# Transformer-style block: gated feed-forward, pooling and convolution mixer, second feed-forward

A Trainium2 kernel in raw Bass for eight cores, and a series of changes to it. Each change is traced through the code, then its result is given.

Each of eight cores takes half of one sequence and handles it as two groups of 1024 tokens, the first with a 32-token halo. The feed-forward layers run in three chunks: `seven` forms each two-by-two block product from seven matrix products in PSUM, and the Scalar and Vector engines combine the banks into tiles such as those of `UTA` or `UTB`. `P.op` is given the buffers an operation reads and writes, and operations are emitted with `wait_ge` calls ahead of them. Small steps wait in queues such as `each`, `late` and `bg`; `seven` pops one entry of `each` after every step, so those steps fall between the matrix products. In the first group's first layer the norm statistics come late: steps that need them are kept in `F.hold` until `go` computes the statistics and puts them at the front of `each`.

## The inputs

The reference program's inputs, by name, type and shape, before any split over the cores:

~~~text
x: float32 [4, 4096, 2048]
ffn1_norm: float32 [1, 2048]
ffn1_w_in: float32 [1, 2048, 11264]
ffn1_w_out: float32 [1, 5632, 2048]
mix_norm: float32 [1, 2048]
w_in: float32 [1, 2048, 7168]
b_in: float32 [1, 7168]
pool_w_grp: float32 [1, 4, 256, 256]
pool_scale: float32 [1, 1024]
pool_w_proj: float32 [1, 1024, 2048]
conv_dw: float32 [1, 31, 1024]
conv_b: float32 [1, 1024]
conv_ln_g: float32 [1, 1024]
conv_ln_b: float32 [1, 1024]
conv_w_proj: float32 [1, 1024, 2048]
w_out: float32 [1, 2048, 2048]
ffn2_norm: float32 [1, 2048]
ffn2_w_in: float32 [1, 2048, 11264]
ffn2_w_out: float32 [1, 5632, 2048]
final_norm: float32 [2048]
~~~

## The kernel

This version passes the check below. Parts that the changes do not touch are left out, as marked.

~~~python
from collections import deque
from contextlib import ExitStack
import numpy as np
import concourse.bass as bass
import concourse.mybir as mybir
from concourse.bass_utils import run_bass_kernel_spmd
F32 = mybir.dt.float32
BF16 = mybir.dt.bfloat16
F16 = mybir.dt.float16
AF = mybir.ActivationFunctionType
ALU = mybir.AluOpType
D = 2048
DFF = 5632
NKD = D // 128
HK = NKD // 2
SEQ = 4096
BATCH = 4
HALO = 32
TB = 1024
TA = TB + HALO
CHUNKS = (7, 7, 8)
CBASE = (0, 14, 28)
POOLW = 1024
CONVW = 1024
KCONV = 31
INW = POOLW + 2 * CONVW + 2 * D
EPS = 1e-6
NBANK = 8
NRAW = 3
PE, ACT, DVE, POOL, SP = "tensor", "scalar", "vector", "gpsimd", "sync"
ENGS = (PE, ACT, DVE, POOL, SP)
# ... lines 32 to 34 left out
C_NF = C_N3 + NKD
C_BIN = C_NF + NKD
C_PSC = C_BIN + INW // 128
C_CVB = C_PSC + 8
C_LNG = C_CVB + 8
C_LNB = C_LNG + 8
C_CVK = C_LNB + 8
C_EPS = C_CVK + 8 * KCONV
C_MASK = C_EPS + 1
C_INVC = C_MASK + 1
NCST = C_INVC + 4 * 16
# ... lines 46 to 57 left out
BIGB = 172544
class Buf:
    __slots__ = ("name", "w", "r", "alias")
    def __init__(self, name):
        self.name = name
        self.w = None
        self.r = []
        self.alias = ()
class Prog:
# ... lines 67 to 75 left out
    def newsem(self, key):
        self.sems[key] = self.stack.enter_context(self.nc.semaphore("s_" + str(key)))
        self.cnt[key] = 0
        return key
# ... lines 80 to 114 left out
        def emit(e, waits=waits, fn=fn, sem=sem, incval=incval):
            for k, v in waits:
                e.wait_ge(sems[k], v)
            fn(e).then_inc(sem, incval)
# ... lines 119 to 128 left out
        def emit(e, waits=waits):
            for k, v in waits:
                e.wait_ge(sems[k], v)
# ... lines 132 to 138 left out
                def body(e, lst=lst):
                    for f in lst:
                        f(e)
# ... lines 142 to 144 left out
    def __init__(self, ap, bufs):
        self.ap, self.bufs = ap, bufs
# ... lines 147 to 158 left out
    def fits(self, key):
        size = 2 if key[0].startswith("ffn") else 1
        lo = self.pos + (self.pos % size)
        old = self.ends[self.freed - 1] if self.freed else 0
        return lo + size - old <= 2 * NRAW, lo, size
# ... lines 164 to 181 left out
    def pump(self):
        if self.plan is None:
            return
        while len(self.units) < len(self.plan) and self.fits(self.plan[len(self.units)])[0]:
            self.send(self.plan[len(self.units)])
# ... lines 187 to 196 left out
    def release(self, k=1):
        self.freed += k
        self.pump()
def emit_program(nc, st, dr, plan):
    P = Prog(nc, st)
    def sb(name, shape, dt):
        return st.enter_context(nc.sbuf_tensor(name, shape, dt))
    BIG = sb("BIG", [128, BIGB // 4], F32)
    CST = sb("CST", [128, NCST], F32)
    ONES = sb("ONES", [128, 128], F32)
    RS = [sb("RSA", [128, TA], F32), sb("RSB", [128, TB], F32)]
    LNT = sb("LNT", [128, TB], F32)
    UH = sb("UH", [128, 8, 16], F32)
    raw = sb("raw", [128, 4096 * NRAW], F16)
    PSUM = st.enter_context(nc.psum_tensor("PSUM", [128, NBANK, 512], F32))
    banks = [PSUM[:, i, :] for i in range(NBANK)]
    marks = []
    def region(name, lo, nbytes):
        assert lo + nbytes <= BIGB, name
        b = Buf(name)
        marks.append((lo, lo + nbytes, b))
        return b
# ... lines 219 to 233 left out
    HA, HB, HC = Half(), Half(), Half()
    HA.i, HA.T, HA.w, HA.np, HA.off = 0, TA, TA // 4, 2, HALO
    HB.i, HB.T, HB.w, HB.np, HB.off = 1, TB, TB // 2, 1, 0
    HC.i, HC.T, HC.w, HC.np, HC.off = 0, TB, TB // 2, 1, 0
    FG = ((0, 2), (2, 4), (4, 6), (6, 7))
    class Forms:
# ... lines 240 to 245 left out
        def rhs(self, f, k, p):
            return self.v[p][:, k, f, :]
        def buf(self, f, k, p):
            return self.b[p][k][(0, 0, 1, 1, 2, 2, 3)[f]]
    HFA = Forms("HFA", XA0, HA.w, 2)
    HIA = Forms("HIA", YA0, HA.w, 2)
    FX = Forms("FX", XB0, HB.w, 1)
    FY = Forms("FY", YB0, HB.w, 1)
# ... lines 254 to 260 left out
        def rows(self):
            return self.t.rearrange("p (m n) w -> p m (n w)", m=2)
    UTA = [Tile4(f"uta{i}", UTA0 + i * 16 * HA.w, HA.w) for i in range(8)]
    UTB = [Tile4(f"utb{i}", UTB0 + i * 16 * HB.w, HB.w) for i in range(4)]
    XTA = [Tile4(f"xta{i}", XA0 + 33792 + i * 16 * HA.w, HA.w) for i in range(4)]
    XTX = [Tile4(f"xtx{i}", XB0 + i * 8192, HB.w) for i in range(7)]
    XTY = Tile4("xty", YB0 + 49152, HB.w)
    class Sums:
        def __init__(self, name, lo):
            self.rs = view(lo, (2, 1024), F16)
            self.es = view(lo + 4096, (2, 1024), F16)
            self.d = view(lo + 8192, (1024,), F16)
            self.b = [region(f"{name}{q}", lo + 4096 * q, 4096 if q < 2 else 2048) for q in range(3)]
    SMA = Sums("sma", SMA0)
    SMB = Sums("smb", SMB0)
    class Temp:
        def __init__(self, name, lo, w):
            self.t = view(lo, (2, w), BF16)
            self.b = region(name, lo, 4 * w)
    THA = Temp("tha", THA0, HA.w)
    THB = Temp("thb", THB0, HB.w)
# ... lines 282 to 289 left out
    TMPC = [Row(f"tmp{i}", o + 2048 * i, 512) for i in range(3)]
    TMPS = [TMPC] + [TMPC + [Row(f"tmpx{S}", lo, 512)] for S, lo in enumerate((XB0 + 54272, YB0 + 53248))]
    o += 3 * 2048
    STG = [Row(f"stg{i}", o + 2048 * i, TB, BF16) for i in range(4)]
    o += 4 * 2048
    ROWP = [Row(f"rowp{i}", o + 8192 * i, TB, F32, 2) for i in range(2)]
    ROWX = [Row(f"rowx{i}", lo, TB, F32, 2) for i, lo in enumerate((XB0 + 50176, CV0))]
    MR = [Row(f"mr{i}", o + 4096 * i, TB) for i in range(4)]
    o += 16384
    UU, PT0, PT1 = [Row(f"uu{i}", o + 4224 * i, HALO + TB) for i in range(3)]
    PT = [PT0, PT1]
    GO = [UU, PT0, PT1]
    assert o + 3 * 4224 <= THB0
    MP = [Row(f"mp{i}", o + 4096 * i, TB) for i in range(2)]
    STGB = STG + [Row(f"stgb{i}", o + 8192 + 2048 * i, TB, BF16) for i in range(2)]
    CG = Row("cg", CV0, HALO + TB)
    CG2 = [Row(f"cg2{i}", lo + 50176, HALO + TB) for i, lo in enumerate((XB0, YB0))]
    CC = Row("cc", CV0 + 4224, TB)
    CNT = Row("cnt", CNT0, TB, BF16)
    LNX = [Row(f"lnx{i}", XB0 + 49152 + 4096 * i, TB) for i in range(2)]
    HPA = view(XA0, (NKD, TA), BF16)
    b_HPA = [region(f"hpa{k}", XA0 + k * TA * 2, TA * 2) for k in range(NKD)]
    HPB = view(YB0 + 16384, (NKD, TB), BF16)
# ... lines 313 to 315 left out
    MXS = [Mix(), Mix()]
# ... lines 317 to 331 left out
    for n, (p, k) in enumerate((p, k) for p in range(2) for k in range(7 + (p == 0))):
        lo = YA0 + 4224 * n if n < 14 else THA0 + 4 * HA.w
        X0[p, k] = view(lo, (2, 528), F32)
        b_X0[p, k] = [region(f"x0{p}_{k}{a}", lo + 2112 * a, 2112) for a in range(2)]
    n = len(marks)
    order = sorted(range(n), key=lambda i: marks[i][0])
    al = [[] for _ in range(n)]
# ... lines 339 to 349 left out
    W = Weights(P, raw, dr, plan, b_stage)
# ... lines 351 to 380 left out
    late4 = deque()
    each = deque()
    def nbank(hold=False):
        i = state["bank"]
        while i in held:
            i = (i + 1) % NBANK
        state["bank"] = (i + 1) % NBANK
        if hold:
            held.add(i)
        return i
    def rot(key, lst):
        i = state[key] % len(lst)
        state[key] += 1
        return lst[i]
    def cst(c):
        return CST[:, c:c + 1]
    def vec(cost, fn, reads, writes):
        state["dve"] = max(state["dve"], state["pe"] - 3.0) + cost
        P.op(DVE, fn, reads=reads, writes=writes)
    def vt(cost, out, in0, in1, op, reads, writes):
        vec(cost, lambda e: e.tensor_tensor(out=out, in0=in0, in1=in1, op=op), reads, writes)
    def vs(cost, out, in0, scalar, in1, op0, op1, reads, writes):
        vec(cost, lambda e: e.scalar_tensor_tensor(out=out, in0=in0, scalar=scalar, in1=in1, op0=op0, op1=op1),
            reads, writes)
    def c1(n):
        return n / 960.0 + 0.16
    def c2(n):
        return n / 1920.0 + 0.1
    def act(out, in_, func, reads, writes, **kw):
        P.op(ACT, lambda e: e.activation(out=out, in_=in_, func=func, **kw), reads=reads, writes=writes)
    def pool_tt(out, in0, in1, op, reads, writes):
        P.op(POOL, lambda e: e.tensor_tensor(out=out, in0=in0, in1=in1, op=op), reads=reads, writes=writes)
    def dma(out, in_, reads, writes, sem):
        P.op(SP, lambda e: e.dma_start(out=out, in_=in_), reads=reads, writes=writes, semkey=sem, incval=16)
    def run_bg():
        while state["dve"] <= state["pe"]:
            for q, gate in ((bg, "bg"), (slow, "slow")):
                if q and state[gate] <= state["pe"]:
                    state["gate"] = gate
                    q.popleft()()
                    break
            else:
                break
    def flush(q):
        while q or timed:
            while q:
                q.popleft()()
            if timed:
                timed.pop(0)[1]()
    def stage():
        if to_stage:
            nm, i = to_stage.popleft()
            q = len(to_stage) % 6
            P.op(POOL, lambda e: e.dma_start(out=dr[nm + "_o16"][i], in_=dr[nm + "_w_out"][i]),
                 writes=[b_stage[nm + "_o16"][i], b_st[q]], semkey=s_st[q], incval=16)
    def later(us, fn):
        timed.append((state["pe"] + us, fn))
        timed.sort(key=lambda x: x[0])
    def idle(us):
        state[state["gate"]] = max(state["dve"], state["pe"]) + us
    def run_timed(key=None):
        while timed and (timed[0][0] <= state["pe"] or key in pending):
            timed.pop(0)[1]()
        while deferred and deferred[0][0] not in pending:
            _, bank, fn = deferred.popleft()
            held.discard(bank)
            fn()
    def evac(key, bank, fn):
        if deferred or key in pending:
            held.add(bank)
            deferred.append((key, bank, fn))
        else:
            fn()
    def mms(bank, w, pairs, reads, start, stop):
        run_timed()
        d = banks[bank][:, 0:w]
        def fn(e):
            ins = None
            last = len(pairs) - 1
            for i, (a, r) in enumerate(pairs):
                ins = e.matmul(d, a, r, start=(start and i == 0), stop=(stop and i == last), skip_group_check=True)
            return ins
        P.op(PE, fn, reads=reads, writes=[b_bank[bank]])
        state["pe"] += len(pairs) * (w / 2400.0 + 0.0025)
    def bk(bank, w):
        return banks[bank][:, 0:w]
    def ones_sum(rhs, rbufs, bank, w, start, stop):
        P.op(PE, lambda e: e.matmul(bk(bank, w), ONES[:], rhs, start=start, stop=stop),
             reads=rbufs + [b_ONES], writes=[b_bank[bank]])
        state["pe"] += 4 * w / 2400.0
    def rstd(bank, h, t0, w):
        rs = RS[h][:, t0:t0 + w]
        act(rs, bk(bank, w), AF.Sqrt, [b_bank[bank], b_CST], [b_RS[h]], bias=cst(C_EPS))
        vec(w * 6 / 960.0, lambda e: e.reciprocal(out=rs, in_=rs), [b_RS[h]], [b_RS[h]])
    def all_stats(h, T):
        bks = []
        for t0, w in groups(T):
            bks.append(nbank(True))
            ones_sum(RS[h][:, t0:t0 + w], [b_RS[h]], bks[-1], w, True, True)
        for (t0, w), bank in zip(groups(T), bks):
            rstd(bank, h, t0, w)
            held.discard(bank)
    def groups(T):
        return [(i * (T // 3), T // 3) for i in range(3)] if T == TA else [(0, 512), (512, 512)]
    def stats_later(h, T, us, then=None):
        pending.add(h)
        def fin():
            all_stats(h, T)
            pending.discard(h)
            if then is not None:
                then()
        later(us, fin)
    PRODUCTS = ((("raw", 0), 3), (("raw", 3), 2), (("d", 0), 6), (("rs", 1), 0), (("rs", 0), 1), (("es", 0), 4),
                (("es", 1), 5))
    def make_sums(ws, sm, nk, part):
        L = nk * 128
# ... lines 497 to 504 left out
    def arm(forms, ws):
        for B in (1, 2, 5, 6):
            mms(B, forms.w, [(ws.ap[:, 0:128], forms.rhs(3, 0, 0))], ws.bufs + [forms.buf(3, 0, 0)], True, True)
    def seven(ws, sm, nk, forms, tiles, nxt, mid=None, first=None):
        L = nk * 128
        w = forms.w
        rawv = ws.ap.rearrange("p (q l) -> p q l", q=4)
        for p in range(len(tiles)):
            lo = 4 * state["set"]
            state["set"] ^= 1
            G, H, V, U = range(lo, lo + 4)
            held.update((G, H, V, U))
            t, tb = tiles[p].t, tiles[p].b
            for step, ((kind, a), f) in enumerate(PRODUCTS):
# ... lines 519 to 526 left out
                def part(B, A, f, ks, start, stop):
                    mms(B, w, [(A[:, k * 128:(k + 1) * 128], forms.rhs(f, k, p)) for k in ks],
                        rb + [forms.buf(f, k, p) for k in ks], start, stop)
                B = (G, U, G, U, V, H, G)[step]
                cuts = () if first is None or p > 0 and len(first) == 1 else first
                if step == 0:
                    for n, (lo_, hi_) in enumerate(cuts):
                        part(G, rawv[:, 0, :], 3, range(lo_, hi_), n == 0, False)
                        part(U, rawv[:, 3, :], 2, range(lo_, hi_), n == 0, False)
                if cuts and step < 2:
                    part(B, A, f, range(cuts[-1][1], nk), False, True)
                else:
# ... lines 539 to 543 left out
                elif step == 2:
                    act(bk(H, w), bk(G, w), AF.Copy, [b_bank[G]], [b_bank[H]])
                    while late:
                        late.popleft()()
                elif step == 4:
                    act(t[:, 1:3, :], PSUM[:, V:V + 2, 0:w], AF.Copy, [b_bank[V], b_bank[U]], tb[1:3])
                    vt(c1(2 * w), t[:, 3::-3, :], t[:, 0, :].unsqueeze(1).to_broadcast([128, 2, w]), t[:, 2:0:-1, :],
                       ALU.subtract, tb[0:3], [tb[0], tb[3]])
                elif step == 6:
                    vt(c1(2 * w), t[:, 0::3, :], PSUM[:, G:G + 2, 0:w], t[:, 0::3, :], ALU.add,
                       [b_bank[G], b_bank[H], tb[0], tb[3]], [tb[0], tb[3]])
                    held.difference_update((G, H, V, U))
                if step > 2 and late4:
                    late4.popleft()()
                if mid is not None:
                    mid(step, p)
                if nxt is not None and p == len(tiles) - 1 and step in (2, 4, 6):
                    nxt(step // 2 - 1)
                if each:
                    each.popleft()()
                run_bg()
    def make_forms(forms, k, p, th=None):
        v, b = forms.v[p], forms.b[p][k]
        w = forms.w
        s = v[:, k, 0:2, :]
        x, bx = (v[:, k, 4:6, :], b[2]) if th is None else (th.t, th.b)
        vt(c2(2 * w), v[:, k, 2:4, :], x[:, ::-1, :], s, ALU.subtract, [b[0], bx], [b[1]])
        vt(c2(w), v[:, k, 6, :], v[:, k, 0, :], v[:, k, 1, :], ALU.add, [b[0]], [b[3]])
        vt(c2(2 * w), v[:, k, 4:6, :], s, x, ALU.add, [b[0], bx], [b[2]])
    def late_all():
        while late:
            late.popleft()()
    class Ffn:
        def __init__(self, nm, h, hf, hid, src, dst, un=False):
            self.un = un
            self.hold = None
            win, self.h, self.hf, self.hid = nm + "_w_in", h, hf, hid
            self.src, self.dst = src, dst
            A = h is HA
            self.sm = SMA if A else SMB
            self.th = THA if A else THB
            self.ut = UTA if A else UTB
            self.n = 0
            self.sets = []
            for c, np_ in enumerate(CHUNKS):
                for i in range(np_):
                    for gu in range(2):
                        self.sets.append((win, 2 * (CBASE[c] // 2 + i) + gu, 8))
                for m in range(8):
                    self.sets.append((nm + "_o16", c * 8 + m, np_))
            self.slot = {}
            self.stop = None
            self.first = None
        def fetch(self, n):
            if n < len(self.sets) and n not in self.slot:
                name, idx, nk = self.sets[n]
                self.slot[n] = W.get(name, idx)
        def next_sums(self, part):
            n = self.n + 1
            if n >= len(self.sets) or n == self.stop:
                return
            self.fetch(n)
            make_sums(self.slot[n], self.sm, self.sets[n][2], part)
        def first_sums(self):
            n = self.n
            self.fetch(n)
            for part in range(3):
                make_sums(self.slot[n], self.sm, self.sets[n][2], part)
        def run_set(self, forms, tiles, mid=None, first=None):
            n = self.n
            seven(self.slot[n], self.sm, self.sets[n][2], forms, tiles, self.next_sums, mid, first)
            self.n += 1
            W.release()
        def arm(self):
            arm(self.hf, self.slot[self.n])
        def chunk_in(self, c, lo=0, hi=None):
            h, ut = self.h, self.ut
            w = h.w
            if c == 0:
                self.arm()
            for i in range(lo, CHUNKS[c] if hi is None else hi):
                while c == 0 and i in (2, 3) and len(each) > 6 * h.np * (3 - i):
                    each.popleft()()
                tg = [rot("ut", ut) for _ in range(h.np)]
                wait = self.hold is not None
                def scale(p, t):
                    rs = RS[h.i][:, p * 2 * w:(p + 1) * 2 * w]
                    vt(c1(4 * w), t.rows(), t.rows(), rs.unsqueeze(1).to_broadcast([128, 2, 2 * w]), ALU.mult,
                       t.b + [b_RS[h.i]], t.b)
                def silu(t):
                    late.append(lambda: act(t.t[:, 1:3, :], t.t[:, 1:3, :], AF.Silu, t.b[1:3], t.b[1:3]))
                    late.append(lambda: act(t.t[:, 0::3, :], t.t[:, 0::3, :], AF.Silu, t.b[0::3], t.b[0::3]))
                def gate_mid(step, p, tg=tg, wait=wait):
                    if step == 6 and not wait:
                        if self.un:
                            scale(p, tg[p])
                        silu(tg[p])
                self.run_set(self.hf, tg, gate_mid, self.first)
                self.first = None
                tu = [rot("ut", ut) for _ in range(h.np)]
                while i == 7 and state["cg2"]:
                    slow.popleft()()
                def product(p, part, i=i, tg=tg, tu=tu):
                    g, u, th = tg[p], tu[p], self.th
                    if part == 0:
                        vs(c1(2 * w), th.t, u.t[:, 1:3, :], 0.5, g.t[:, 1:3, :], ALU.mult, ALU.mult,
                           u.b[1:3] + g.b[1:3], [th.b])
                    else:
                        vs(c1(2 * w), self.hid.v[p][:, i, 0:2, :], u.t[:, 0::3, :], 0.5, g.t[:, 0::3, :],
                           ALU.mult, ALU.mult, u.b[0::3] + g.b[0::3], [self.hid.b[p][i][0]])
                        make_forms(self.hid, i, p, th)
                def up_mid(step, p, tg=tg, product=product, wait=wait):
                    if wait:
                        if step == 6:
                            (each if self.hold is None else self.hold).extend(
                                [lambda: scale(p, tg[p]), lambda: silu(tg[p]), late_all, lambda: None,
                                 lambda: scale(p, tg[p]), lambda: (product(p, 0), product(p, 1))])
                    elif step == 3 and self.un:
                        scale(p, tg[p])
                    elif step == 4 or step == 6:
                        product(p, step // 2 - 2)
                self.run_set(self.hf, tu, up_mid)
                stage()
            while len(to_stage) % 8:
                stage()
            late_all()
        def xrows(self, nm, m, p):
            h = self.h
            d = dr[nm + "AB"[h.i]].rearrange("q (a m) t -> q a m t", a=2)
            return d[:, :, m, p * 2 * h.w:(p + 1) * 2 * h.w], [b_D[nm][h.i][m + 8 * a][p] for a in range(2)]
        def chunk_out(self, c, un=None, homes=None, stats=True):
            h, ut = self.h, self.ut
            w, np_ = h.w, h.np
            full = c == len(CHUNKS) - 1 and stats
            plus = c == 0 and self.src != self.dst
            np_n = CHUNKS[c]
            g = [ut[i * np_:(i + 1) * np_] for i in range(4)]
            xts, cts = [], [g[i] for i in (2, 3, 0, 1)]
            after = 2
            if homes is not None:
                cts, xts = [[t] for t in homes], [[t] for t in ut[1:4]]
            elif full and h is HA:
                xts, cts = [XTA[0:2], XTA[2:4], g[3]], g[0:3]
            elif full:
                xts, cts = [[XTY], g[3]], g[0:3]
            elif plus:
                xts, cts, after = [g[3]], [g[2], g[0], g[1]], 1
            elif c == 2:
                cts, after = g, 0
            def load_x(m, p):
                t = xts[m % len(xts)][p]
                ap, db = self.xrows(self.src if plus else self.dst, m, p)
                dma(t.rows(), ap, db, t.b, t.sem)
            def put(m, p, t):
                ap, db = self.xrows(self.dst, m, p)
                if full or plus:
                    dma(ap, t.rows(), t.b, db, t.sem)
                else:
                    P.op(POOL, lambda e: e.dma_start(out=ap, in_=t.rows(), accum_op=ALU.add),
                         reads=t.b, writes=db, semkey=t.sem2, incval=16)
            for p in range(np_ if xts else 0):
                load_x(0, p)
            for m in range(8):
                tc = cts[m % len(cts)]
                xm = xts[m % len(xts)] if xts else None
                def fin(p, m=m, tc=tc, xm=xm):
                    t, x = tc[p], xm[p]
# ... lines 711 to 713 left out
                    work = [lambda a=a: square(p, a, m, t, x) for a in range(2)]
                    if un is not None:
                        work += [lambda a=a: gain(p, a, m, t) for a in range(2)]
                    late4.extend(work if m < 7 else work[2:] + work[:2])
                def gain(p, a, m, t):
                    k = m + 8 * a
                    H, b_H = ((HPA, b_HPA), (HPB, b_HPB))[h.i]
                    act(H[:, k, p * 2 * w:(p + 1) * 2 * w], t.rows()[:, a, :], AF.Copy,
                        t.b[2 * a:2 * a + 2] + [b_CST], [b_H[k]], scale=cst(un + k))
                def square(p, a, m, t, x):
                    rows, xr = t.rows()[:, a, :], x.rows()[:, a, :]
                    bt, bx = t.b[2 * a:2 * a + 2], x.b[2 * a:2 * a + 2]
                    act(xr, rows, AF.Square, bt, bx)
                    rs = RS[h.i][:, p * 2 * w:(p + 1) * 2 * w]
                    if m == 0 and a == 0:
                        vec(c2(2 * w), lambda e: e.tensor_copy(out=rs, in_=xr), bx, [b_RS[h.i]])
                    else:
                        vt(c1(2 * w), rs, rs, xr, ALU.add, bx + [b_RS[h.i]], [b_RS[h.i]])
                def mid(step, p, fin=fin, m=m):
                    if full and step == (5 if len(xts) == 2 else 3) and p == np_ - 1 and m < 7:
                        for q in range(np_):
                            load_x(m + 1, q)
                    if step == 6:
                        if xts:
                            fin(p)
                        if plus and m < 7:
                            load_x(m + 1, p)
                        if homes is None:
                            put(m, p, tc[p])
                self.run_set(self.hid, tc, mid, [(0, np_n - 1)] if m == 0 else None)
            for q in (late, late4):
                while q:
                    q.popleft()()
            state["ut"] = after * np_
    def norm_forms(forms, k, p, rows, rbufs, cg, h):
# ... lines 749 to 758 left out
    def pair_rows(nm, h, k):
        return dr[nm + "AB"[h]].rearrange("q (a m) t -> q a m t", a=2)[:, :, k, :]
    def pair_load(nm, h, k, tiles):
        r = tiles[k % 2]
        dma(r.t, pair_rows(nm, h, k), [b_D[nm][h][k + 8 * a][p] for a in range(2) for p in range(2)], [r.b], r.sem)
    def prep_stats(nm, h):
        def use(k):
            r = ROWP[k % 2]
            act(r.t, r.t, AF.Square, [r.b], [r.b])
            for a in range(2):
                rs, x = RS[h][:, 0:TB], r.t[:, a, :]
                if k == 0 and a == 0:
                    vec(c2(TB), lambda e, x=x, rs=rs: e.tensor_copy(out=rs, in_=x), [r.b], [b_RS[h]])
                else:
# ... lines 773 to 783 left out
    def prep_forms(nm, h, cg, forms, tiles=None, pace=0.0):
        tiles = tiles or ROWP
        for k in range(10):
            def step(k=k):
# ... lines 788 to 790 left out
                if k < 8:
                    pair_load(nm, h, k, tiles)
                idle(4.0 if k < 2 and not pace else pace)
            bg.append(step)
    LNV = ((CG.t[:, 0:TB], CG.b, CG.sem), (CC.t, CC.b, CC.sem))
    def conv_bg(S):
        cur = {}
        def load(j):
            t = CG2[S] if state["ffn"] and cur.get(j - 1) is CG else CG
            cur[j] = t
            state["cg2"] = max(state["cg2"], t is not CG)
            bufs = [b_GD[0][j]] + ([b_GD[1][j]] if S else [])
            if S == 0:
# ... lines 804 to 807 left out
        def tap(j, t):
            if t == 0 and j not in cur:
                load(j)
                slow.appendleft(lambda: tap(j, t))
                idle(12.0)
                return
            if t == 6 and j < 7 and state["ffn"]:
                load(j + 1)
            g = cur[j]
# ... lines 817 to 838 left out
        def leave(g):
            if g is not CG:
                state["cg2"] = False
        def square_add(c, cb, sq, sb_):
# ... lines 843 to 849 left out
            def first():
                add(mu, b_RS[S], c, cb)
                idle(2.0)
            def second():
                act(sq, c, AF.Square, [cb], [sb_])
                idle(2.0)
            return [first, second, lambda: add(q, b_LNT, sq, sb_)]
        missed, summed = [], []
        def ready(j):
            for t in range(KCONV):
                slow.append(lambda t=t: tap(j, t))
            slow.append(lambda: done(j))
        def again(n=0):
            if n < len(missed):
                t, b, sem = LNV[n % 2]
                dma(t, dr["CD"][S, missed[n]], [b_CD[S][missed[n]]], [b], sem)
# ... lines 866 to 872 left out
        def moments():
            mu, q = RS[S][:, 0:TB], LNT[:]
            def means(s):
# ... lines 876 to 879 left out
                for out, ob, b, fn in ((mu, b_RS[S], b1, AF.Copy), (q, b_LNT, b1, AF.Square), (CC.t, CC.b, b2, AF.Copy)):
                    act(out[:, sl], bk(b, 512), fn, [b_bank[b]], [ob], scale=float(D // CONVW))
                held.difference_update((b1, b2))
                idle(5.0)
            def variances():
                vt(c1(TB), q, CC.t, q, ALU.subtract, [CC.b, b_LNT], [b_LNT])
                idle(3.0)
            def roots():
                act(LNT[:], LNT[:], AF.Sqrt, [b_LNT, b_CST], [b_LNT], bias=cst(C_EPS))
                idle(3.0)
            def inverses():
                vec(TB * 6 / 960.0, lambda e: e.reciprocal(out=LNT[:], in_=LNT[:]), [b_LNT], [b_LNT])
            for fn in (inverses, roots, variances, lambda: means(1), lambda: means(0)):
                slow.appendleft(fn)
        def last():
            slow.append(again)
            slow.append(lambda: idle(8.0))
            slow.append(moments)
        return ready, last
    def ln_bg(S):
# ... lines 900 to 903 left out
        def load(j):
            t, b, sem = tiles[j % 2]
            dma(t, dr["CD"][S, j], [b_CD[S][j]], [b], sem)
        def use(j):
            t, b, _ = tiles[j % 2]
            vt(c1(TB), t, t, mu, ALU.subtract, [b, b_RS[S]], [b])
            vt(c1(TB), t, t, q, ALU.mult, [b, b_LNT], [b])
        def put(j):
            t, b, _ = tiles[j % 2]
            if S == 0:
                act(mx.CN[:, j, :], t, AF.Silu, [b, b_CST], [mx.b_CN[j]], bias=cst(C_LNB + j), scale=cst(C_LNG + j))
            else:
                act(CNT.t, t, AF.Silu, [b, b_CST], [CNT.b], bias=cst(C_LNB + j), scale=cst(C_LNG + j))
                dma(dr["CN"][:, j, :], CNT.t, [CNT.b], [b_CND[j]], CNT.sem)
        def steps(j):
# ... lines 919 to 934 left out
    def need_cn(S):
        while not normed[S]:
            (slow if S else bg).popleft()()
    def proj(ws, m, h, hb, t0, w, nk=NKD, kw=128):
        bank = nbank()
        mms(bank, w, [(ws.ap[:, k * kw + m * 128:k * kw + (m + 1) * 128], h[:, k, t0:t0 + w]) for k in range(nk)],
            ws.bufs + list(hb[0:nk]), True, True)
        return bank
    def ntmp():
        return rot("tmp", TMPS[state["mix"]])
    def mul_rs(bank, w, S, t0):
        t = ntmp()
        vt(c1(w), t.t[:, 0:w], bk(bank, w), RS[S][:, t0:t0 + w], ALU.mult, [b_bank[bank], b_RS[S]], [t.b])
        return t.t[:, 0:w], t.b
    def sig(bank, w, S, t0, c, un, out=None, ob=None):
        src, sbf = mul_rs(bank, w, S, t0) if un else (bk(bank, w), b_bank[bank])
        if out is None and un:
            out, ob = src, sbf
        elif out is None:
# ... lines 954 to 957 left out
    def mix_a(S, un, hook=None):
# ... lines 959 to 961 left out
        T = (TA, TB)[S]
# ... lines 963 to 967 left out
        for j in range(8):
            go = GO[j % len(GO)]
            lo = 0 if S == 0 else HALO
            ts = {}
            def gate(bank, s, j=j, ts=ts):
                t0, w = gs[s]
                ts[s] = sig(bank, w, S, t0, C_BIN + 16 + j, un)
            def value(bank, s, j=j, go=go, ts=ts):
                t0, w = gs[s]
                src, sbf = mul_rs(bank, w, S, t0) if un else (bk(bank, w), b_bank[bank])
                g, gb = ts[s]
                vs(c1(w), go.t[:, lo + t0:lo + t0 + w], src, cst(C_BIN + 8 + j), g, ALU.add, ALU.mult,
                   [sbf, gb, b_CST], [go.b])
            for unit, fn in (((POOLW + CONVW) // 128 + j, gate), (POOLW // 128 + j, value)):
                ws = W.get("w_in", unit)
                first = j == 0 and fn is gate
                bks = [nbank(True) for _ in gs] if first else []
                for s in range(len(bks)):
                    t0, w = gs[s]
                    mms(bks[s], w, [(ws.ap[:, k * 128:(k + 1) * 128], H[:, k, t0:t0 + w]) for k in early],
                        ws.bufs + [b_H[k] for k in early], True, False)
                for s in range(len(gs)):
                    t0, w = gs[s]
                    if first:
# ... lines 992 to 1000 left out
            if deferred:
                run_timed(S)
            dma(dr[f"GD{S}"][j], go.t[:, lo:lo + T], [go.b], [b_GD[S][j]], go.sem)
            conv_ready(j)
        def pool_items(gi, m):
# ... lines 1006 to 1011 left out
                def add(src=src, dst=dst, sh=sh, n=n):
                    vt(c1(n), dst.t[:, 16:16 + n], src.t[:, 16:16 + n], src.t[:, 16 - sh:16 - sh + n], ALU.add,
                       [src.b], [dst.b])
                if step == 0:
                    def add(src=src, dst=dst):
                        vt(c1(HALO + TB), dst.t[:, 1:HALO + TB], src.t[:, 1:HALO + TB], src.t[:, 0:HALO + TB - 1],
                           ALU.add, [src.b], [dst.b])
                else:
                    def add(src=src, dst=dst, sh=sh):
                        a = 2 * sh - 1
                        vt(c1(HALO + TB), dst.t[:, a:HALO + TB], src.t[:, a:HALO + TB],
                           src.t[:, a - sh:HALO + TB - sh], ALU.add, [src.b], [dst.b])
# ... lines 1024 to 1051 left out
        def store(st_, nm, bufs, j):
            dma(dr[nm][S, j], st_.t, [st_.b], [bufs[S][j]], st_.sem)
# ... lines 1054 to 1062 left out
        def grp(gi, ws):
            for m in range(2):
                j = 2 * gi + m
                for _, r0 in rg:
                    bank = proj(ws, m, mx.PLD, mx.b_P, r0, 512, 2, 256)
                    act(mx.MX[:, j, r0:r0 + 512], bk(bank, 512), AF.Copy, [b_bank[bank], b_CST], [mx.b_MX[j]],
                        scale=cst(C_PSC + j))
            run_bg()
        for b in range(4):
# ... lines 1072 to 1077 left out
            W.release()
        if hook is not None:
            hook()
            state["mix"] = S + 1
# ... lines 1082 to 1102 left out
    def load_cn():
        mx = MXS[1]
        for q in range(4):
            dma(mx.CN[:, 2 * q:2 * q + 2, :], dr["CN"][:, 2 * q:2 * q + 2, :], b_CND[2 * q:2 * q + 2],
                mx.b_CN[2 * q:2 * q + 2], s_cn[q])
# ... lines 1108 to 1135 left out
        def load(j):
            t = MR[j % 4]
            dma(t.t, x1[:, j, off:off + TB], b_D["X1"][S][j], [t.b], t.sem)
            return t
# ... lines 1140 to 1167 left out
        def __init__(self, r):
            self.t, self.b, self.sem = r.t[:, 0:TB], r.b, r.sem
    MR2 = [_V(CG), _V(CC)]
    def final_bg(h):
        x2, rs = dr["X2" + "AB"[h]], RS[h][:, 0:TB]
        def load(k):
            r = MR2[k % 2]
            dma(r.t, x2[:, k, :], b_D["X2"][h][k], [r.b], r.sem)
        def square(k):
            r = MR2[k % 2]
            act(r.t, r.t, AF.Square, [r.b], [r.b])
# ... lines 1179 to 1184 left out
        def norm(k):
            r = MR2[k % 2]
            vs(c1(TB), r.t, r.t, cst(C_NF + k), rs, ALU.mult, ALU.mult, [r.b, b_RS[h], b_CST], [r.b])
            dma(dr["out" + "AB"[h]][:, k, :], r.t, [r.b], b_D["out"][h][k], r.sem)
        def step1(k):
            if k >= 2:
                acc(k - 2)
            if k < NKD:
                load(k)
            if k >= 1 and k <= NKD:
                square(k - 1)
            idle(12.0)
# ... lines 1197 to 1205 left out
        for k in range(NKD + 2):
            bg.append(lambda k=k: step2(k))
    dma(CST[:], dr["cst"], [], [b_CST], s_c)
    P.op(DVE, lambda e: e.memset(ONES[:], 1.0 / D), writes=[b_ONES])
    X0[1, 7] = None
    x_rows = {}
    for p in range(2):
        for k in range(8):
            src = pair_rows("x", 0, k)[:, :, p * 528:(p + 1) * 528]
            if X0[p, k] is None:
                for a, (t, b) in enumerate(((LNT, b_LNT), (RS[1], b_RS[1]))):
                    dma(t[:, 0:528], src[:, a, :], [], [b], s_x0[15 + a])
                x_rows[p, k] = [(LNT[:, 0:528], b_LNT), (RS[1][:, 0:528], b_RS[1])]
            else:
                dma(X0[p, k], src, [], b_X0[p, k], s_x0[8 * p + k])
                x_rows[p, k] = [(X0[p, k][:, a, :], b_X0[p, k][a]) for a in range(2)]
    F = Ffn("ffn1", HA, HFA, HIA, "x", "X1", un=True)
    F.fetch(0)
    def start_forms(p, k):
        w = HA.w
        v, b = HFA.v[p][:, k], HFA.b[p][k]
        (xa, ba), (xb, bb) = ((x.rearrange("q (n w) -> q n w", w=w), bx) for x, bx in x_rows[p, k])
        act(v[:, 0:5:4, :], xa, AF.Copy, [ba, b_CST], [b[0], b[2]], scale=cst(C_N1 + k))
        vec(c2(2 * w), lambda e: e.tensor_scalar(out=v[:, 1:6:4, :], in0=xb[:, ::-1, :], scalar1=cst(C_N1 + k + 8),
                                                 scalar2=None, op0=ALU.mult), [bb, b_CST], [b[0], b[2]])
        make_forms(HFA, k, p)
    def start_square(p, k, a):
        x, b = x_rows[p, k][a]
        rs = RS[0][:, p * 528:(p + 1) * 528]
        act(x, x, AF.Square, [b], [b])
        if k == 0 and a == 0:
            vec(c2(528), lambda e: e.tensor_copy(out=rs, in_=x), [b], [b_RS[0]])
        else:
            vt(c1(528), rs, rs, x, ALU.add, [b, b_RS[0]], [b_RS[0]])
    for k in range(8):
        start_forms(0, k)
    F.first_sums()
    start_forms(1, 0)
    F.first = [(k, k + 1) for k in range(7)]
    each.extend([lambda k=k: start_forms(1, k) for k in range(1, 8)])
    F.hold = []
    def go():
        all_stats(0, TA)
        held_back, F.hold = F.hold, None
        each.extendleft(held_back[::-1])
    each.extend([lambda k=k, a=a: start_square(0, k, a) for k in range(8) for a in range(2)])
    each.extend([lambda k=k: (start_square(1, k, 0), start_square(1, k, 1)) for k in range(8)])
    each.extend([lambda: None] * 6 + [go])
    state["pe"] = state["dve"]
    for c in range(3):
        F.chunk_in(c)
        F.chunk_out(c, un=C_N2)
    stats_later(0, TA, 2.0)
    prep_stats("x", 1)
    prep_forms("x", 1, C_N1, FY)
    conv_last = mix_a(0, True)
    flush(bg)
    inline[0] = state["ffn"] = True
    conv_last()
    F = Ffn("ffn1", HB, FY, FX, "x", "X1")
    F.first_sums()
    for c in range(3):
        state["ffn"] = c < 2
        F.chunk_in(c)
        F.chunk_out(c, un=C_N2)
    flush(bg)
    stats_later(1, TB, 10.0)
    ln_bg(0)
    def between():
        need_cn(0)
        mix_b(0)
        stats_later(0, TB, 30.0, lambda: prep_forms("X2", 0, C_N3, FX))
    conv_last = mix_a(1, True, between)
    flush(bg)
    inline[1] = state["ffn"] = True
    conv_last()
    ln_bg(1)
    F = Ffn("ffn2", HC, FX, FY, "X2", "X2")
    F.first_sums()
    for c in range(2):
        F.chunk_in(c)
        F.chunk_out(c)
    need_cn(1)
    load_cn()
    F.stop = F.n + 2
    F.chunk_in(2, 0, 1)
    mix_b(1)
    stats_later(1, TB, 30.0)
    F.first_sums()
    F.arm()
    F.chunk_in(2, 1)
    run_timed(1)
    prep_forms("X2", 1, C_N3, FX, ROWX, 5.0)
# ... lines 1299 to 1301 left out
    F = Ffn("ffn2", HB, FX, FY, "X2", "X2")
# ... lines 1303 to 1316 left out
    P.wait_for(SP, [b for h in b_D["out"] for row in h for b in row])
    if plan is not None:
        P.emit_all()
    return W.asked
SHAPES = {
# ... lines 1322 to 1324 left out
def build_nc(plan):
    nc = bass.Bass("TRN2", target_bir_lowering=False)
    dr = {}
    def din(name, shape):
        dr[name] = nc.dram_tensor(name, list(shape), F32, kind="ExternalInput").ap()
    def dint(name, shape, dt=F32):
        dr[name] = nc.dram_tensor(name, list(shape), dt, kind="Internal").ap()
# ... lines 1332 to 1336 left out
    for nm in ("ffn1_w_out", "ffn2_w_out"):
# ... lines 1338 to 1343 left out
        for c, np_ in enumerate(CHUNKS):
            t = nc.dram_tensor(f"{nm[0:4]}_o16_{c}", [8, 128, 4 * np_ * 128], F16, kind="Internal").ap()
# ... lines 1346 to 1356 left out
    for h in "AB":
        dr["out" + h] = nc.dram_tensor("out" + h, [128, NKD, TB], F32, kind="ExternalOutput").ap()
# ... lines 1359 to 1361 left out
def pack_consts(inp, hf):
    c = np.zeros((128, NCST), np.float32)
    def put(col, vec):
        n = vec.shape[0] // 128
        c[:, col:col + n] = vec.reshape(n, 128).T
# ... lines 1367 to 1384 left out
def quads(w, kpairs, mpairs):
    K, M = w.shape
    w4 = w.reshape(K // 128, 128, M // 128, 128)
    k1, k2 = [a for a, _ in kpairs], [b for _, b in kpairs]
    out = np.empty((len(mpairs), 128, 4, len(kpairs), 128), np.float32)
    for i, (m1, m2) in enumerate(mpairs):
        for q, (m, kk) in enumerate(((m1, k1), (m1, k2), (m2, k1), (m2, k2))):
            out[i, :, q] = w4[kk, :, m, :].transpose(1, 0, 2)
    return out.reshape(len(mpairs), 128, -1)
def make_in_maps(inp):
    x = np.asarray(inp["x"], np.float32)
    shared = {}
    half = [(k, k + HK) for k in range(HK)]
    for nm in ("ffn1", "ffn2"):
        win = np.asarray(inp[nm + "_w_in"], np.float32).reshape(D, 2 * DFF)
        wout = np.asarray(inp[nm + "_w_out"], np.float32).reshape(DFF, D)
        mp = []
        for c, np_ in enumerate(CHUNKS):
# ... lines 1403 to 1407 left out
    def plain(w, K, M, n):
        w = np.asarray(w, np.float32).reshape(K // 128, 128, M // n, n)
        return np.ascontiguousarray(w.transpose(2, 1, 0, 3)).reshape(M // n, 128, -1)
    shared["w_in"] = plain(inp["w_in"], D, INW, 128)
    shared["w_out"] = plain(inp["w_out"], D, D, 128)
    shared["pool_w_proj"] = plain(inp["pool_w_proj"], POOLW, D, 256)
    shared["conv_w_proj"] = plain(inp["conv_w_proj"], CONVW, D, 256)
    g = np.asarray(inp["pool_w_grp"], np.float32).reshape(4, 2, 128, 256)
    shared["pool_w_grp"] = np.ascontiguousarray(g.transpose(0, 2, 1, 3)).reshape(4, 128, 512)
    small = {k: np.asarray(v, np.float32) for k, v in inp.items()
             if k in ("ffn1_norm", "mix_norm", "ffn2_norm", "final_norm", "b_in", "pool_scale", "conv_b",
                      "conv_ln_g", "conv_ln_b", "conv_dw")}
    csts = [pack_consts(small, hf) for hf in range(2)]
    maps = []
    for c in range(8):
        b, hf = divmod(c, 2)
        t0 = hf * (SEQ // 2)
        xs = x[b, t0:t0 + 2 * TB, :]
        halo = x[b, t0 - HALO:t0, :] if hf else np.zeros((HALO, D), np.float32)
        xs = np.concatenate([halo, xs]).reshape(HALO + 2 * TB, NKD, 128).transpose(2, 1, 0)
        m = {"xA": np.ascontiguousarray(xs[:, :, 0:TA]), "xB": np.ascontiguousarray(xs[:, :, TA:]), "cst": csts[hf]}
        m.update(shared)
        maps.append(m)
    return maps
OUTS = ("outA", "outB")
def unpack(res, c):
    hf = c % 2
    y = np.concatenate([res[n].transpose(2, 1, 0).reshape(TB, D) for n in OUTS])
    return y, slice(hf * 2 * TB, (hf + 1) * 2 * TB)
_NC_CACHE = {}
def kernel(**inputs):
    if "nc" not in _NC_CACHE:
        _, plan = build_nc(None)
        _NC_CACHE["nc"] = build_nc(plan)[0]
    nc = _NC_CACHE["nc"]
    maps = make_in_maps(inputs)
    res = run_bass_kernel_spmd(nc, maps, core_ids=list(range(8)))
    out = np.empty((BATCH, SEQ, D), np.float32)
    for c in range(8):
        y, sl = unpack(res.results[c], c)
# ... lines 1448 to 1450 left out
~~~

## The check

Each version is built for the chip and then run in the instruction-level simulator with its race detector on. The run must end, and the outputs must be finite and agree with the reference within bounds. A version can fail by a data race (a PSUM bank conflict among them), a semaphore race, a deadlock, NaN or inf, wrong values, a read of memory that it has not written, or a refusal by the build. The simulator fills memory that was never written with NaN and refuses most reads of bytes that still belong to an earlier tile.

## Change 1, to the kernel above

~~~diff
--- before.py
+++ after.py
@@ -622,10 +622,7 @@
             if c == 0:
                 self.arm()
             for i in range(lo, CHUNKS[c] if hi is None else hi):
-                while c == 0 and i in (2, 3) and len(each) > 6 * h.np * (3 - i):
-                    each.popleft()()
                 tg = [rot("ut", ut) for _ in range(h.np)]
-                wait = self.hold is not None
                 def scale(p, t):
                     rs = RS[h.i][:, p * 2 * w:(p + 1) * 2 * w]
                     vt(c1(4 * w), t.rows(), t.rows(), rs.unsqueeze(1).to_broadcast([128, 2, 2 * w]), ALU.mult,
@@ -633,8 +630,8 @@
                 def silu(t):
                     late.append(lambda: act(t.t[:, 1:3, :], t.t[:, 1:3, :], AF.Silu, t.b[1:3], t.b[1:3]))
                     late.append(lambda: act(t.t[:, 0::3, :], t.t[:, 0::3, :], AF.Silu, t.b[0::3], t.b[0::3]))
-                def gate_mid(step, p, tg=tg, wait=wait):
-                    if step == 6 and not wait:
+                def gate_mid(step, p, tg=tg):
+                    if step == 6 and self.hold is None:
                         if self.un:
                             scale(p, tg[p])
                         silu(tg[p])
@@ -652,12 +649,11 @@
                         vs(c1(2 * w), self.hid.v[p][:, i, 0:2, :], u.t[:, 0::3, :], 0.5, g.t[:, 0::3, :],
                            ALU.mult, ALU.mult, u.b[0::3] + g.b[0::3], [self.hid.b[p][i][0]])
                         make_forms(self.hid, i, p, th)
-                def up_mid(step, p, tg=tg, product=product, wait=wait):
-                    if wait:
+                def up_mid(step, p, tg=tg, product=product):
+                    if self.hold is not None:
                         if step == 6:
-                            (each if self.hold is None else self.hold).extend(
-                                [lambda: scale(p, tg[p]), lambda: silu(tg[p]), late_all, lambda: None,
-                                 lambda: scale(p, tg[p]), lambda: (product(p, 0), product(p, 1))])
+                            self.hold += [lambda: scale(p, tg[p]), lambda: silu(tg[p]), late_all,
+                                          lambda: scale(p, tg[p]), lambda: product(p, 0), lambda: product(p, 1)]
                     elif step == 3 and self.un:
                         scale(p, tg[p])
                     elif step == 4 or step == 6:
@@ -1248,9 +1244,8 @@
         all_stats(0, TA)
         held_back, F.hold = F.hold, None
         each.extendleft(held_back[::-1])
-    each.extend([lambda k=k, a=a: start_square(0, k, a) for k in range(8) for a in range(2)])
-    each.extend([lambda k=k: (start_square(1, k, 0), start_square(1, k, 1)) for k in range(8)])
-    each.extend([lambda: None] * 6 + [go])
+    each.extend([lambda p=p, k=k, a=a: start_square(p, k, a) for p in range(2) for k in range(8) for a in range(2)])
+    each.extend([lambda: None] * 3 + [go])
     state["pe"] = state["dve"]
     for c in range(3):
         F.chunk_in(c)
~~~

The change makes `gate_mid` and `up_mid` read `self.hold` when called, removes the draining loop at `i in (2, 3)`, splits the deferred products, and re-spaces the squares queued ahead of `go`. Two things are to be checked: whether every gate set and its up set take the same side of `self.hold`, and whether the held-back steps run before `UTA` tiles are written again.

`seven` calls `mid`, then pops one entry of `each`, at every step; seven steps and two passes make 14 pops a set. Ahead of `go` stand 7 forms, 32 squares and 3 empty steps, so `go` is pop 43. The gate set of `i = 1` covers pops 29 to 42. `self.hold` is still a list there, so `gate_mid` leaves both tiles alone. Pop 43 ends step 0 of the up set and sets `F.hold` to `None`. From step 3 `up_mid` takes the immediate side: one `scale`, then `product`, on gate tiles that never had `silu` or the `scale` before it.

The held-back list has 12 entries, all of `i = 0`. They are pops 44 to 55, and the up set ends at pop 56, before `i = 2` takes the same `UTA` tiles.

The split parts add a second fault: pop 48, at step 5, overwrites `THA` between the step 4 write and step 6 read of `i = 1`. The raw gate was already multiplied at step 4, so the missing `silu` comes first. The hidden block of `i = 1` is wrong.

Verdict: it gives wrong values.

Result: the version gave wrong values.

~~~text
output 0 (4, 4096, 2048): relative error 5.596e-02 (under 2e-2 is asked for); farthest at (1, 2729, 244): 0.5731427073478699 for 0.08400102704763412
~~~

## Change 2, to the kernel above

~~~diff
--- before.py
+++ after.py
@@ -622,8 +622,6 @@
             if c == 0:
                 self.arm()
             for i in range(lo, CHUNKS[c] if hi is None else hi):
-                while c == 0 and i in (2, 3) and len(each) > 6 * h.np * (3 - i):
-                    each.popleft()()
                 tg = [rot("ut", ut) for _ in range(h.np)]
                 wait = self.hold is not None
                 def scale(p, t):
@@ -655,9 +653,8 @@
                 def up_mid(step, p, tg=tg, product=product, wait=wait):
                     if wait:
                         if step == 6:
-                            (each if self.hold is None else self.hold).extend(
-                                [lambda: scale(p, tg[p]), lambda: silu(tg[p]), late_all, lambda: None,
-                                 lambda: scale(p, tg[p]), lambda: (product(p, 0), product(p, 1))])
+                            (each if self.hold is None else self.hold).extend([lambda: scale(p, tg[p]), lambda: silu(tg[p]), late_all,
+                                          lambda: scale(p, tg[p]), lambda: product(p, 0), lambda: product(p, 1)])
                     elif step == 3 and self.un:
                         scale(p, tg[p])
                     elif step == 4 or step == 6:
~~~

The change removes the loop that drains `each` at `i in (2, 3)` and queues the two deferred `product` parts as separate entries in place of an empty step and a pair. Two things are to be checked: whether nothing else writes `THA` between the two parts of a product, and whether each deferred entry runs before the `UTA` tiles it reads are rewritten.

`THA` is written by `product(p, 0)` and read by `make_forms` in `product(p, 1)`. Each set pops 14 entries, and 7 + 16 + 8 + 6 entries stand before `go`, so `go` is pop 38, in the gate set of `i = 1`. The 12 held entries of `i = 0` follow as pops 39 to 50, with the parts at 43 and 44, then 49 and 50. For `i = 1`, `wait` is true, so its 12 entries go to `each` and are pops 51 to 62, with the parts at 55 and 56, then 61 and 62. Parts are always neighbours, and `up_mid` makes no immediate product until the up set of `i = 2`, which starts at pop 71. `THA` keeps its contents.

`UTA` has 8 tiles and an iteration takes 4. The entries of `i = 0` end at pop 50, while the gate set of `i = 2`, which takes those tiles again, starts after pop 56. The entries of `i = 1` end at pop 62, in that gate set, and their tiles return only at `i = 3`. The removed loop would have found 6 entries at `i = 2`, under its limit of 12, and none at `i = 3`.

Verdict: it passes the check.

Result: the version passed the check.

## Change 3, to the kernel above

~~~diff
--- before.py
+++ after.py
@@ -652,12 +652,11 @@
                         vs(c1(2 * w), self.hid.v[p][:, i, 0:2, :], u.t[:, 0::3, :], 0.5, g.t[:, 0::3, :],
                            ALU.mult, ALU.mult, u.b[0::3] + g.b[0::3], [self.hid.b[p][i][0]])
                         make_forms(self.hid, i, p, th)
-                def up_mid(step, p, tg=tg, product=product, wait=wait):
-                    if wait:
+                def up_mid(step, p, tg=tg, product=product):
+                    if self.hold is not None:
                         if step == 6:
-                            (each if self.hold is None else self.hold).extend(
-                                [lambda: scale(p, tg[p]), lambda: silu(tg[p]), late_all, lambda: None,
-                                 lambda: scale(p, tg[p]), lambda: (product(p, 0), product(p, 1))])
+                            self.hold += [lambda: scale(p, tg[p]), lambda: silu(tg[p]), late_all,
+                                          lambda: scale(p, tg[p]), lambda: product(p, 0), lambda: product(p, 1)]
                     elif step == 3 and self.un:
                         scale(p, tg[p])
                     elif step == 4 or step == 6:
~~~

The change makes `up_mid` test `self.hold` when called instead of the captured `wait`, appends deferred work to `self.hold` only, and splits the two product parts. Two things are to be checked: whether every gate tile that `gate_mid` leaves under `wait` is scaled and passed through `silu` before its product, and whether `THA` keeps its contents between the two parts of a deferred product.

`gate_mid` tests `wait`, which is captured at the top of each iteration; `up_mid` now tests `self.hold` at the call. Each set pops 14 entries of `each`, and 7 + 16 + 8 + 6 entries stand before `go`, so `go` is pop 38. That is step 2 of the second pass in the gate set of `i = 1`, pops 29 to 42. `wait` was captured as true before pop 29, so `gate_mid` skips `scale` and `silu` for both tiles. In the up set, pops 43 to 56, `self.hold` is `None`. `up_mid` therefore does one `scale` at step 3 and `product` at steps 4 and 6, and nothing ever queues `silu` for these tiles.

The held entries of `i = 0` are pops 39 to 50, with product parts at 43 and 44, then 49 and 50. In the first pass `THA` is written at step 4, before pop 47, and read at step 6, before pop 49. In the second pass `each` is empty after pop 50. `THA` keeps its contents.

The hidden block of `i = 1` is thus built from raw gate values in both passes, and `chunk_out` carries it into the output.

Verdict: it gives wrong values.

Result: the version gave wrong values.

~~~text
output 0 (4, 4096, 2048): relative error 4.567e-02 (under 2e-2 is asked for); farthest at (3, 2546, 1350): 0.3261343240737915 for 0.7695493102073669
~~~

## Change 4, to the kernel above

~~~diff
--- before.py
+++ after.py
@@ -622,8 +622,6 @@
             if c == 0:
                 self.arm()
             for i in range(lo, CHUNKS[c] if hi is None else hi):
-                while c == 0 and i in (2, 3) and len(each) > 6 * h.np * (3 - i):
-                    each.popleft()()
                 tg = [rot("ut", ut) for _ in range(h.np)]
                 wait = self.hold is not None
                 def scale(p, t):
@@ -1248,9 +1246,8 @@
         all_stats(0, TA)
         held_back, F.hold = F.hold, None
         each.extendleft(held_back[::-1])
-    each.extend([lambda k=k, a=a: start_square(0, k, a) for k in range(8) for a in range(2)])
-    each.extend([lambda k=k: (start_square(1, k, 0), start_square(1, k, 1)) for k in range(8)])
-    each.extend([lambda: None] * 6 + [go])
+    each.extend([lambda p=p, k=k, a=a: start_square(p, k, a) for p in range(2) for k in range(8) for a in range(2)])
+    each.extend([lambda: None] * 3 + [go])
     state["pe"] = state["dve"]
     for c in range(3):
         F.chunk_in(c)
~~~

The change removes the loop that drains `each` at `i in (2, 3)`, queues every `start_square` as its own entry, and puts three empty steps instead of six before `go`. Two things are to be checked: whether `go` runs where `gate_mid` and `up_mid` still agree on `wait`, and whether the held-back entries are popped before the `UTA` tiles they use are rewritten.

`wait` is computed once per iteration and bound as a default in both `gate_mid` and `up_mid`, so one iteration cannot split. Entries ahead of `go` are 7 forms, 32 squares and 3 empty steps; at 14 pops a set, `go` is pop 43, step 0 of the up set of `i = 1`. For `i = 0` and `i = 1` `wait` is true: the gate is left alone and `up_mid` queues `scale`, `silu`, `scale` and product. At step 6 of that up set `self.hold` is `None`, so the entries go to `each`. For `i = 2` `wait` is false on both sides.

The squares are pops 8 to 39, so `RS[0]` is complete when `all_stats` reads it. Most of the `X0` rows they read share `YA0` with `HIA`, which the first product writes at pop 49.

`UTA` has 8 tiles, 4 per iteration. The held entries of `i = 0` are pops 44 to 55, and `i = 2` starts after pop 56. The entries of `i = 1` are pops 56 to 67, ahead of `i = 3`, which starts after pop 84. The removed loop would have found 11 entries against 12, then none.

Verdict: it passes the check.

Result: the version passed the check.
